# A change to a kernel

A Trainium2 kernel in Tile. Each change is traced through the code before it is run; then its result is given, and at the end why.

## The inputs

From the reference program:

~~~python
D_MODEL = 2048
BATCH = 1
SEQ = 256
DEPTH = 2
N_MIXERS = 2
N_LAYERS_A = (DEPTH + N_MIXERS - 1) // N_MIXERS
N_LAYERS_B = DEPTH // N_MIXERS
CHUNK = 64
EPS = 1e-6
A_HEADS = 8
A_DV = D_MODEL // A_HEADS
A_DK = A_DV // 2
A_QK = A_HEADS * A_DK
A_V = A_HEADS * A_DV
A_IN = 2 * A_QK + 2 * A_V + 4 * A_HEADS
B_EXPAND = 128
B_HEADS = D_MODEL // B_EXPAND
B_DK = B_EXPAND
B_DV = D_MODEL // B_HEADS
B_F = B_HEADS * B_DK
B_V = B_HEADS * B_DV
B_IN = 3 * B_F + 2 * B_V
D_FF = 5504
CONV_W = 3
kernel_name = "hybrid_mlstm_hgrn2_convglu_encoder"
_drawn_inputs = setup_inputs
def setup_inputs(seed: int = 0) -> dict:
    key = jax.random.key(seed)
    ks = jax.random.split(key, 20)
    f32 = jnp.float32
    nrm = lambda k, shape, scale: jax.random.normal(k, shape, f32) * scale
    i_bias = -3.0 + 0.1 * jax.random.normal(ks[0], (N_LAYERS_A, 2, A_HEADS), f32)
    f_bias = jnp.linspace(3.0, 6.0, A_HEADS, dtype=f32) + 0.1 * jax.random.normal(ks[1], (N_LAYERS_A, 2, A_HEADS), f32)
    b_gate = jnp.stack([i_bias[:, 0], f_bias[:, 0], i_bias[:, 1], f_bias[:, 1]], axis=1).reshape(N_LAYERS_A, 4 * A_HEADS)
    return {
        "x": jax.random.normal(ks[2], (BATCH, SEQ, D_MODEL), f32),
        "norm_mix_g": 1.0 + nrm(ks[3], (DEPTH, D_MODEL), 0.02),
        "norm_ffn_g": 1.0 + nrm(ks[4], (DEPTH, D_MODEL), 0.02),
        "mlstm_w_in": nrm(ks[5], (N_LAYERS_A, D_MODEL, A_IN), D_MODEL ** -0.5),
        "mlstm_b_gate": b_gate,
        "mlstm_head_g": 1.0 + nrm(ks[6], (N_LAYERS_A, A_V), 0.02),
        "mlstm_w_out": nrm(ks[7], (N_LAYERS_A, A_V, D_MODEL), A_V ** -0.5),
        "hgrn_w_in": nrm(ks[8], (N_LAYERS_B, D_MODEL, B_IN), D_MODEL ** -0.5),
        "hgrn_lb": nrm(ks[9], (DEPTH, B_F), 0.5),
        "hgrn_head_g": 1.0 + nrm(ks[10], (N_LAYERS_B, B_V), 0.02),
        "hgrn_w_out": nrm(ks[11], (N_LAYERS_B, B_V, D_MODEL), B_V ** -0.5),
        "ffn_w_up": nrm(ks[12], (DEPTH, D_MODEL, 2 * D_FF), D_MODEL ** -0.5),
        "ffn_conv_w": nrm(ks[13], (DEPTH, CONV_W, D_FF), CONV_W ** -0.5),
        "ffn_conv_b": nrm(ks[14], (DEPTH, D_FF), 0.02),
        "ffn_w_down": nrm(ks[15], (DEPTH, D_FF, D_MODEL), D_FF ** -0.5),
        "final_g": 1.0 + nrm(ks[16], (D_MODEL,), 0.02),
    }
def setup_inputs(seed=0):
    import zlib
    import numpy as np
    out = dict(_drawn_inputs(seed))
    spreads = {}
    factors = {'mlstm_head_g': 3.77,
     'hgrn_head_g': 21.318,
     'ffn_conv_b': 3.556,
     'final_g': 8.444,
     'norm_ffn_g': 3.522}
    for name, (base, spread) in spreads.items():
        noise = np.random.default_rng([zlib.crc32(name.encode()), seed]).standard_normal(out[name].shape)
        drawn = base * np.exp(spread * noise) if base else spread * noise
        out[name] = __import__('jax').numpy.asarray(drawn.astype(out[name].dtype))
    for name, factor in factors.items():
        out[name] = (out[name] * factor).astype(out[name].dtype)
    return out
~~~

## The kernel

This version passes the check below. Parts that the changes do not touch are left out, as marked.

~~~python
from contextlib import ExitStack
import numpy as np
import concourse.bass as bass
import concourse.tile as tile
from concourse import mybir
F32 = mybir.dt.float32
F32R = mybir.dt.float32r
I32 = mybir.dt.int32
AF = mybir.ActivationFunctionType
ALU = mybir.AluOpType
PSUM = bass.MemoryType.PSUM
P = 128
T = 256
D = 2048
KT = D // P
FT = 5504 // P
FA = 22
FB = FT - FA
AH = 8
BH = 16
EPS = 1e-6
QSCALE = 128 ** -0.5
BIG = 1.0e4
NEG = -3.0e38
_COLS = [
# ... lines 26 to 32 left out
NPP = _n
STEP = 1.9
SPREAD = 2.4
LOOK = 3
RAW = 3
WB = 4
MORE = 2
MIX = 5
LEAD = 48
TEMP = 3
GATES = 4 * AH
SEVEN = (range(10), range(1, 9)), (range(10), range(1, 8))
FLY = (), (5,), (), ()
FIRST = 7
SPLIT = (0, 1, 6), (0, 1, 6)
END = 3
SCRATCH = 4096
SEVEN_MIX = (2, 4, 6)
QUAD = 32
TMS = (0, 4, 8, 11, 15, 18, 21)
LEVELS = (1, 2, 4, 8, 16, 32, 64)
FINE = 5
C_ID, C_MF, C_MB, C_SUM, C_LV = 0, 128, 384, 640, 768
MASKS = C_LV - C_MF
NCST = C_LV + FINE * QUAD
def trunk_kernel(ctx, tc, xT, x_d, fg_d, pp_d, cst_d, w_gate, w_first, w_aq, w_ak, w_av, w_ao, w_aout, w_ao2,
# ... lines 59 to 61 left out
    keep = ctx.enter_context(tc.tile_pool(name="keep", bufs=1))
    wpool = ctx.enter_context(tc.tile_pool(name="wpool", bufs=1))
    ev = ctx.enter_context(tc.tile_pool(name="ev", bufs=1))
    psm = ctx.enter_context(tc.tile_pool(name="psm", bufs=4, space=PSUM))
    psa = ctx.enter_context(tc.tile_pool(name="psa", bufs=4, space=PSUM))
    pp = keep.tile([P, NPP], F32, name="pp")
    ident = keep.tile([P, P + 32], F32, name="ident")[:, 0:P]
    ones = keep.tile([P, P], F32, name="ones")
    pad = keep.tile([P, 8], F32, name="pad")
    hmx = keep.tile([P, 2], F32, name="mhalf")
    hm = keep.tile([P, 2, D], F32, name="hm")
    def col(name, i):
        o = OFF[name] + i
        return pp[:, o:o + 1]
    def aux(name):
        return psa.tile([P, 512], F32, tag="aux", name=name)
    class Side:
        def __init__(self):
            self.now, self.jobs = 0.0, []
        def push(self, gen):
            self.jobs.append([gen, self.now])
        def step(self, job):
            try:
                job[1] = self.now + (next(job[0]) or STEP)
            except StopIteration:
                self.jobs.remove(job)
        def tick(self, dt):
            self.now += dt
            for job in list(self.jobs):
                if job[1] <= self.now:
                    self.step(job)
        def until(self, ready):
            while not ready():
                assert self.jobs
                for job in list(self.jobs):
                    self.step(job)
        def drain(self):
            self.until(lambda: not self.jobs)
    side, held = Side(), []
    class Chunk:
        def __init__(self, kind, src, nk, x, done, before=None, last=False, swap=(), first=False, paced=False, fixed=False):
            self.last, self.swap, self.first, self.paced, self.fixed = last, swap, first, paced, fixed
            self.kind, self.src, self.nk, self.x, self.done, self.before = kind, src, nk, x, done, before
            self.width = {"fm": 256, "tm": 512, "st": 512}[kind]
    pin = tc.keep_in_program_order
    turns = dict(w=0, t=0)
    def load_raw(src, b0, b1, start=nc.sync.dma_start):
        raw = wpool.tile([P, 2048], F32, tag="raw", bufs=RAW, name="raw")
        start(raw[:, :b1 - b0], src[:, b0:b1])
        return raw
    def split_weights(chunks):
        def parts(r, m, pin=lambda ins: ins, more=None):
            where, bufs = wpool, WB
            if more is not None:
                turns["w"] += 1
                if turns["w"] % 3 == 0:
                    where, bufs = more, MORE
            wh, wl = (where.tile([P, 1024], F32R, tag=n, bufs=bufs, name=n) for n in ("wh", "wl"))
            pin(act.copy(wh[:, :m], r))
            pin(dve.tensor_tensor(wl[:, :m], r, wh[:, :m].bitcast(F32), ALU.subtract))
            return wh, wl
# ... lines 123 to 153 left out
    def temporary(pool_, name):
        ff = pool_.name == "ff"
        return pool_.tile([P, 1536], F32, tag="avc" if ff else name, bufs=TEMP if ff else 2, name=name)
    def split_squares(ch, parts):
        units, raws, kept = (ch.nk + 1) // 2, {}, {}
        side.until(lambda: all(ch.waits))
        def raw(u):
            if u not in raws and u < units:
                n = 1536 if u in ch.stored else min(2048, 1024 * ch.nk - 2048 * u)
                raws[u] = load_raw(ch.src, 2048 * u, 2048 * u + n)
                if u in ch.stored:
                    kept[u] = temporary(ch.pool, "T")
                    nc.sync.dma_start(kept[u], ch.stored[u][:, 0:1536])
                    nc.sync.dma_start(raws[u][:, 1536:2048], ch.stored[u][:, 1536:2048])
            return raws.get(u)
        def combine(u):
            r, T = raw(u), temporary(ch.pool, "T")
            B11, B22, B21, B12 = (r[:, j * 512:(j + 1) * 512] for j in range(4))
            T2, T3, T4 = (T[:, j * 512:(j + 1) * 512] for j in range(3))
            for x, y, out in ((B12, B22, T3), (B12, B11, B12), (B22, B12, T2), (B21, T2, T4)):
                dve.tensor_tensor(out, x, y, ALU.subtract)
            kept[u] = T
        for u in range(units):
            r = raw(u)
            hold = pin if u - 1 in ch.seven and u not in ch.seven else lambda ins: ins
            yield *parts(r[:, 0:1024], 1024, hold, ch.pool), 1
            if u + 1 in ch.seven and u + 1 not in ch.stored:
                combine(u + 1)
            if u in ch.seven:
                yield *parts(kept[u][:, 0:1024], 1024, more=ch.pool), 1
            if 2 * u + 1 < ch.nk:
                yield *parts(r[:, 1024:2048], 1024, hold, ch.pool), 1
            if u in ch.seven:
                yield *parts(kept[u][:, 1024:1536], 512, more=ch.pool), 1
    def banks():
        return [psm.tile([P, 512], F32, tag="mm", name="mm") for _ in range(2)]
    def squares_by_seven(ch, fetch, ready):
        P1, P6, P7, P5 = psm_ = banks() + banks()
        C11, C12, C21, C22 = psa_ = [aux("pc") for _ in range(4)]
        begun = set()
        held.append(ch)
        def product(ps, x, w, stop, pin=lambda ins: ins, bank=None):
            (xh, xl), (wh, wl) = x, w
            bank = bank or id(ps)
            for i, (a, b) in enumerate(((xh, wh), (xh, wl), (xl, wh))):
                pin(pe.matmul(ps, a, b, start=bank not in begun, stop=stop and i == 2))
                begun.add(bank)
        def half(x, t):
            return x[:, t * P:(t + 1) * P], x[:, T + t * P:T + (t + 1) * P]
        def block(p, i):
            return tuple(w[:, i * 512:(i + 1) * 512] for w in p)
        def ending(u0):
            while len(ready) < ch.nk - 2 * u0:
                fetch()
            for t in range(2):
                c, todo, left = (C11, C12, C21, C22)[2 * t:2 * t + 2], [], iter(ready)
                for k in range(2 * u0, ch.nk, 2):
                    p, x0 = next(left)[:2], half(ch.x(k), t)
                    todo += [(0, x0, block(p, 0))]
                    if k + 1 == ch.nk:
                        todo += [(1, x0, block(p, 1))]
                        break
                    q, x1 = next(left)[:2], half(ch.x(k + 1), t)
                    todo += [(1, x1, block(p, 1)), (0, x1, block(q, 0)), (1, x0, block(q, 1))]
                if t:
                    todo.sort(key=lambda o: o[0])
                end = [max(i for i, o in enumerate(todo) if o[0] == j) for j in range(2)]
                tail = [o for o in todo if o[0]] if t else []
                for i, (j, x, w) in enumerate(todo[:len(todo) - len(tail)]):
                    product(c[j], x, w, i == end[j], pin)
                if t:
                    rest, n = psm.tile([P, 512], F32, tag="mm", name="rest"), len(tail) - 1
                    for i, (_, x, w) in enumerate(tail):
                        product(c[1][:, 0:256], x, [v[:, 0:256] for v in w], i == n, pin, id(c[1]))
                    for i, (_, x, w) in enumerate(tail):
                        product(rest[:, 0:256], x, [v[:, 256:512] for v in w], i == n, pin, id(rest))
                    c = (*c, rest)
                ch.half(c, t)
        units, last = (ch.nk + 1) // 2, max(ch.seven)
        alone = max(set(range(units)) - set(ch.seven))
        for u in range(units):
            if ch.last and u == units - END:
                ending(u)
                held.pop()
                return
            fetch()
            p = ready.pop(0)
            end = u == units - 1
            if 2 * u + 1 == ch.nk:
                x = ch.x(2 * u)
                for ps, t, w in ((C11, 0, 0), (C12, 0, 1), (C21, 1, 0), (C22, 1, 1)):
                    product(ps, half(x, t), block(p[:2], w), True)
                side.tick(2.7)
# ... lines 247 to 249 left out
            def products(*them):
                for ps, x, w in them:
                    product(ps, x, w, u == last if ps in psm_ else end)
                    side.tick(0.65)
            def piece():
                fetch()
                q = ready.pop(0)[:2]
                return block(q, 0), block(q, 1)
            B11, B22 = block(p[:2], 0), block(p[:2], 1)
            if u in ch.seven:
                S1, S3, S2, S4 = ch.sums(u)
                products((P1, A11, B11))
                if not end:
                    products((C12, S4, B22))
                T2, T3 = piece()
                products((P6, S2, T2), (P7, S3, T3))
                B21, T1 = piece()
                if not end:
                    products((C11, A12, B21))
                products((P5, S1, T1))
                T4, _ = piece()
                if not end:
                    products((C21, A22, T4))
                if u == last:
# ... lines 274 to 279 left out
            for ps, (x, w), (y, v) in ((C11, (A11, B11), (A12, B21)), (C12, (A11, B12), (A12, B22)),
                                       (C21, (A21, B11), (A22, B21)), (C22, (A21, B12), (A22, B22))):
                product(ps, x, w, False)
                product(ps, y, v, end or ps is C22 and u == alone)
                side.tick(1.3)
        held.pop()
        ch.done(psa_)
    def stream(chunks):
        pieces = split_weights(chunks)
        ready = []
        def fetch():
            p = next(pieces, None)
            if p is not None:
                ready.append(p)
        for _ in range(LOOK):
            fetch()
        for ch in chunks:
# ... lines 297 to 303 left out
            while k < ch.nk:
                fetch()
                wh, wl, n = ready.pop(0)
                if ch.kind == "fm":
                    ops = [(kk, f, part) for kk in range(n) for f in range(2) for part in "hl"]
                    for i in ch.swap:
                        i -= 2 * k
                        if 0 <= i < 2 * n - 1:
                            ops[2 * i + 1:2 * i + 3] = ops[2 * i + 2], ops[2 * i + 1]
                    hold = pin if ch.fixed else lambda ins: ins
                    for kk, f, part in ops:
                        x = ch.x(k + kk)
                        c = kk * ch.width + f * P
                        if part == "h":
                            hold(pe.matmul(ps[f], wh[:, c:c + P], x, start=k + kk == 0, stop=False))
                            continue
# ... lines 320 to 337 left out
    def split(dst, src, gcol, pin=lambda ins: ins):
        pin(act.activation(dst[:, 0:T], src, AF.Copy, scale=gcol))
        pin(dve.scalar_tensor_tensor(dst[:, T:2 * T], src, gcol, dst[:, 0:T].bitcast(F32), ALU.mult, ALU.subtract))
    def fm_sum(mp, ps, dst):
        b = mp.tile([P, T], F32, tag="b", bufs=3, name="b")
        act.copy(b, ps[:, T:2 * T])
        dve.tensor_tensor(dst, ps[:, 0:T], b, ALU.add)
    def fm_scaled(mp, ps, R, dst, scale=None):
        fm_sum(mp, ps, dst)
        if scale is None:
            dve.tensor_tensor(dst, dst, R, ALU.mult)
        else:
            dve.scalar_tensor_tensor(dst, dst, scale, R, ALU.mult, ALU.mult)
    def late(dst, src):
        tc.keep_in_program_order(nc.sync.dma_start(dst, src))
    def aside(dst, src):
        tc.keep_in_program_order(pool.dma_start(dst, src))
    class Norm:
        def __init__(self, gname, goff):
            self.g, self.o = gname, goff
            self.xs, self.rc_, self.R_ = [None] * KT, None, None
        def take(self, k, src, g=None, *pin):
            self.xs[k] = keep.tile([P, 2 * T], F32R, tag=f"xt{k}", name=f"xt{k}")
            split(self.xs[k], src, col(self.g, self.o + k) if g is None else g, *pin)
        def squares(self, c, pin=lambda ins: ins):
            if c == 0:
                self.ss = ev.tile([P, 2, 4], F32, tag="ss8", bufs=2, name="ss8")
            cs = slice(512 * c, 512 * c + 512)
            for t in range(2):
                square(hm[:, t, cs], self.ss[:, t, c:c + 1], pin)
        def total(self, pin=lambda ins: ins):
            ss = self.ss
            pin(dve.tensor_tensor(ss[:, :, 0:2], ss[:, :, 0:2], ss[:, :, 2:4], ALU.add))
            pin(dve.tensor_tensor(ss[:, :, 0:1], ss[:, :, 0:1], ss[:, :, 1:2], ALU.add))
        def add(self, c):
            self.squares(c)
            side.push(self.turn(c))
        def turn(self, c):
            yield 2.5
            while held and not held[-1].rest:
                yield 1.0
            for k0 in (4 * c, 4 * c + 2):
                pz = psm.tile([P, 512], F32, tag="mm", name="pz") if held else aux("pz")
# ... lines 381 to 391 left out
        def finish(self):
            sums = [self.ss[:, t, 0:1] for t in range(2)]
            rc = ev.tile([P, 2], F32, tag="rc", bufs=2, name="rc")
            for t in range(2):
                dve.tensor_scalar(rc[:, t:t + 1], sums[t], 1.0 / D, EPS, ALU.mult, ALU.add)
            pool.tensor_tensor(rc, rc, hmx, ALU.pow)
            self.rc_ = rc
        def spread(self):
            dg = ev.tile([P, T], F32, tag="dg", bufs=1, name="dg")
            for t in range(2):
                dve.tensor_scalar(dg[:, t * P:(t + 1) * P], ident, self.rc_[:, t:t + 1], None, ALU.mult)
            pr = aux("pr")
            for t in range(2):
                pe.matmul(pr[:, t * P:(t + 1) * P], ones[:, 0:P], dg[:, t * P:(t + 1) * P], start=True, stop=True)
            self.R_ = ev.tile([P, T], F32, tag="R", bufs=1, name="R")
            act.copy(self.R_, pr[:, 0:T])
        @property
        def R(self):
            side.until(lambda: self.R_ is not None)
            return self.R_
        @property
        def rc(self):
            side.until(lambda: self.rc_ is not None)
            return self.rc_
        def x(self, k):
            side.until(lambda: self.xs[k] is not None)
            return self.xs[k]
    class FinalNorm:
        def begin(self, mp):
            small = mp.tile([P, 64], F32, name="fss")
            self.ss = small[:, 0:8].rearrange("p (a b) -> p a b", a=2)
            self.rc = small[:, 8:10]
        def load(self):
            self.g = [keep.tile([P, 512], F32, tag=f"xt{c}", name=f"fg{c}") for c in range(4)]
            for c in range(4):
                pool.dma_start(self.g[c], fg_d[:, c * 512:(c + 1) * 512].broadcast_to([P, 512]))
        def add(self, c):
            cs = slice(512 * c, 512 * c + 512)
            for t in range(2):
                square(hm[:, t, cs], self.ss[:, t, c:c + 1])
            side.push(self.scale(c))
        def scale(self, c):
            cs = slice(512 * c, 512 * c + 512)
            yield 3.0
            for t in range(2):
                dve.tensor_tensor(hm[:, t, cs], hm[:, t, cs], self.g[c], ALU.mult)
                yield 2.0
            if c == 1:
                ss = self.ss
                dve.tensor_tensor(ss[:, :, 0:1], ss[:, :, 0:1], ss[:, :, 1:2], ALU.add)
                dve.tensor_scalar(self.rc, ss[:, :, 0], 1.0 / D, EPS, ALU.mult, ALU.add)
        def half(self, ps, t):
            side.drain()
            ss, rc = self.ss[:, t], self.rc[:, t:t + 1]
            dve.tensor_tensor(hm[:, t, 1024:1536], hm[:, t, 1024:1536], ps[0], ALU.add)
            square(hm[:, t, 1024:1536], ss[:, 2:3])
            dve.tensor_scalar(rc, ss[:, 2:3], 1.0 / D, rc, ALU.mult, ALU.add)
            last = keep.tile([P, 512], F32, tag=f"xt{4 + t}", name="fl")
            h = hm[:, t, 1536:2048]
            dve.tensor_tensor(h, h, ps[1], ALU.add)
            m = 256 if t else 512
            dve.scalar_tensor_tensor(last[:, 0:m], h[:, 0:m], 1.0 / D, h[:, 0:m], ALU.mult, ALU.mult, accum_out=ss[:, 3:4])
            dve.tensor_tensor(rc, rc, ss[:, 3:4], ALU.add)
            if t:
                h = h[:, m:512]
                dve.tensor_tensor(h, h, ps[2][:, 0:m], ALU.add)
                dve.scalar_tensor_tensor(last[:, m:512], h, 1.0 / D, h, ALU.mult, ALU.mult, accum_out=ss[:, 2:3])
                dve.tensor_tensor(rc, rc, ss[:, 2:3], ALU.add)
            pool.tensor_tensor(rc, rc, hmx[:, 0:1], ALU.pow)
            pieces = (0, 512), (1024, 1536), (512, 1024), (1536, 2048)
            if t:
# ... lines 463 to 470 left out
    def square(src, total, pin=lambda ins: ins):
        jk = ev.tile([P, 512], F32, tag="jk", bufs=1, name="jk")
        pin(act.activation(jk, src, AF.Square, accum_out=total))
    def head_scale(ss, width):
        rs = ev.tile([P, 2], F32, tag="rs", bufs=6, name="rs")
        dve.tensor_scalar(rs, ss, 1.0 / width, EPS, ALU.mult, ALU.add)
        pool.tensor_tensor(rs, rs, hmx, ALU.pow)
        return rs
    def project(wsrc, nk, x, norm):
        def done(c):
            def f_(ps):
                for t in range(2):
                    h = hm[:, t, 512 * c:512 * c + 512]
                    dve.tensor_tensor(h, h, ps[t], ALU.add)
                if norm is not None:
                    norm.add(c)
            return f_
        return [Chunk("tm", wsrc(c), nk, x, done(c)) for c in range(4)]
    def slot(j, name, more=None):
        where = keep if j < KT else more
        return where.tile([P, 2 * T], F32R, tag=f"yt{j}", name=f"{name}{j}")
    def token_sums(mp, i, a, b, S, last=None):
        m = 384 if last else 512
        sx = mp.tile([P, 2 * m], F32R, tag=f"sx{i}", name="sx")
        for i, (x, y, op) in enumerate(((a[:, P:T], b[:, P:T], ALU.add), (a[:, P:T], a[:, 0:P], ALU.subtract),
                                        (S[:, 0:P], a[:, 0:P], ALU.subtract), (b[:, 0:P], S[:, 2 * P:3 * P], ALU.subtract))):
            dve.tensor_tensor(S[:, i * P:(i + 1) * P], x, y, op)
        act.copy(sx[:, 0:m], S[:, 0:m])
        dve.tensor_tensor(sx[:, m:2 * m], S[:, 0:m], sx[:, 0:m].bitcast(F32), ALU.subtract)
        if last:
            act.copy(last[0], S[:, m:512])
            dve.tensor_tensor(last[1], S[:, m:512], last[0].bitcast(F32), ALU.subtract)
        return [(sx[:, i * P:(i + 1) * P], sx[:, m + i * P:m + (i + 1) * P]) for i in range(m // P)] + ([last] if last else [])
    def pair(src, nk, c0, x, sums, norm, seven):
        def part(t, c):
            o = 512 * (c0 + c)
            return hm[:, t, o:o + 512]
        def mid(ps):
            P1, P6, P7, P5 = ps
            u = ev.tile([P, 512], F32, tag="jk", bufs=1, name="u")
            pin(act.copy(u, P1))
            pin(dve.tensor_tensor(part(0, 0), part(0, 0), P1, ALU.add))
            dve.tensor_tensor(u, u, P6, ALU.add)
            dve.tensor_tensor(part(0, 1), part(0, 1), P5, ALU.add)
            dve.tensor_tensor(part(0, 1), part(0, 1), u, ALU.add)
            dve.tensor_tensor(part(1, 1), part(1, 1), P5, ALU.add)
            dve.tensor_tensor(u, u, P7, ALU.add)
            pool.tensor_tensor(part(1, 0), part(1, 0), u, ALU.add)
            pool.tensor_tensor(part(1, 1), part(1, 1), u, ALU.add)
        def done(ps):
            for c in range(2):
                for t in range(2):
                    h = part(t, c)
                    dve.tensor_tensor(h, h, ps[2 * t + c], ALU.add)
                if norm is not None and c == 0:
                    norm.add(c0)
            if norm is not None:
                side.push(second())
        def second():
            yield 3.0
            norm.add(c0 + 1)
        ch = Chunk("st", src, nk, x, done)
        ch.mid, ch.seven, ch.sums = mid, seven, sums
        ch.stored, ch.waits, ch.pool, ch.ends, ch.rest = {}, (), None, False, False
        return ch
    def prepare(tiles, todo, first, period, finished, start, ahead):
        loaded = []
        def load(i):
            if i < len(todo):
                r = tiles(i)
                for j in range(2):
                    start(r[j], todo[i][0][:, j * 1024:(j + 1) * 1024])
                loaded.append(r)
# ... lines 544 to 564 left out
    def prepare_early(mp, layer, first, period):
        todo, finished = early[layer]
        side.push(prepare(lambda i: [mp.tile([P, 1024], F32, tag=f"p{j}", name="praw") for j in range(2)],
                          todo, first, period, finished, late, False))
    def store(ch, src, u, todo):
        ch.stored[u] = tscr[turns["t"]]
        turns["t"] += 1
        todo.append((src[:, 2048 * u:2048 * (u + 1)], ch.stored[u]))
    def mixed(w, w2, x, norm, close, layer=None):
        c0, _, _, c3 = project(lambda c: w[c // 3], KT, x, norm)
        op, SX, first = ExitStack(), {}, c0.done
        def sums(u):
            side.until(lambda: u in SX)
            return SX[u]
        two = pair(w2, KT, 1, x, sums, norm, SEVEN_MIX)
        if layer is not None:
            for u in SEVEN_MIX:
                store(two, w2, u, early[layer][0])
            two.waits = [early[layer][1]]
        def token():
            for i, u in enumerate(SEVEN_MIX):
                f = temporary(two.pool, "f")
                for j in range(2):
                    y = x(2 * u + j).bitcast(F32)
                    dve.tensor_tensor(f[:, j * T:(j + 1) * T], y[:, 0:T], y[:, T:2 * T], ALU.add)
                SX[u] = token_sums(two.pool, i, f[:, 0:T], f[:, T:2 * T], f[:, 2 * T:4 * T])
                yield 5.0
        def done(ps):
            side.drain()
            close()
            two.pool = op.enter_context(tc.tile_pool(name="op", bufs=1))
            two.pool.tile([P, LEAD], F32, name="lead")
            first(ps)
            side.push(token())
        c0.done, c3.before = done, op.close
        return [c0, two, c3]
    def mlstm(norm, nxt):
        YT = [None] * KT
        H = 64
        stack, startup = ExitStack(), ExitStack()
        masks = stack.enter_context(tc.tile_pool(name="mk", bufs=1)).tile([P, MASKS], F32, name="masks")
        MF, MB, SUM = (masks[:, o - C_MF:o - C_MF + n] for o, n in ((C_MF, 256), (C_MB, 256), (C_SUM, 128)))
        sp = startup.enter_context(tc.tile_pool(name="sp", bufs=1))
        gx = sp.tile([P, KT + KT * T], F32, name="gx")
        wg = sp.tile([P, KT * GATES], F32, name="wg")
        gw = wg.rearrange("p (k c) -> p k c", k=KT)
        hx = gx[:, KT:].rearrange("p (k t) -> p k t", k=KT)
        box = {}
        def load(loaded, follower):
            raws = [keep.tile([P, 512], F32, tag=f"yt{k}", name=f"raw{k}") for k in range(KT)]
            def w(k):
                pin(nc.sync.dma_start(raws[k], w_first[:, k * 512:(k + 1) * 512]))
            def x(q, a, b):
                q.dma_start(gx[:, a:b], xT[:, a:b])
# ... lines 619 to 627 left out
            for b in (0, 2048):
                r = wpool.tile([P, 2048], F32, tag="raw", bufs=RAW, name="raw")
# ... lines 630 to 639 left out
        def first_x(k, pin=None):
            if pin is not None:
                norm.take(k, hx[:, k], gx[:, k:k + 1], pin)
            return norm.xs[k]
        def begin():
            c = stack.enter_context(tc.tile_pool(name="cols", bufs=1))
            box["cc"] = c.tile([P, 2, H], F32, name="cc")
            box["emn"] = c.tile([P, 2, H], F32, name="emn")
            mp = box["mp"] = stack.enter_context(tc.tile_pool(name="ml", bufs=1))
            box["V"] = [mp.tile([P, 2, 2, 258], F32R, name=name) for name in ("Vh", "Vl")]
            for i, v in enumerate(box["V"]):
                for t in range(2):
                    pool.tensor_copy(v[:, t, :, 256:258], pad[:, 4 * i:4 * i + 4].rearrange("p (a b) -> p a b", a=2))
        def gates(gs):
            with tc.tile_pool(name="gt", bufs=1) as gp:
                R = norm.R
                gz = gp.tile([P, T], F32, name="gz")
# ... lines 657 to 660 left out
                xf = gp.tile([H, T], F32, tag="xf", name="xf")
                e = gp.tile([H, T], F32, name="e")
                u = gp.tile([H, T], F32, tag="u", name="u")
                l = gp.tile([H, T], F32, tag="l", name="l")
                lf = gp.tile([H, T], F32, name="lf")
# ... lines 666 to 675 left out
                B = gp.tile([H, T], F32, tag="l", name="B")
# ... lines 677 to 683 left out
                C = gp.tile([H, T + 2], F32, name="C")
                M = gp.tile([H, T + 2], F32, tag="u", name="M")
                m = gp.tile([H, T], F32, tag="xf", name="m")
# ... lines 687 to 693 left out
                def turn():
                    pt = aux("pt")
                    for t in range(2):
                        pe.transpose(pt[:, t * H:(t + 1) * H], C[:, 1 + t * P:1 + (t + 1) * P], ident[0:H, 0:H])
                        pe.transpose(pt[:, P + t * H:P + (t + 1) * H], m[:, t * P:(t + 1) * P], ident[0:H, 0:H])
                    act.copy(box["cc"], pt[:, 0:P].rearrange("p (a b) -> p a b", a=2))
                    act.activation(box["emn"], pt[:, P:2 * P].rearrange("p (a b) -> p a b", a=2), AF.Exp, scale=-1.0)
# ... lines 701 to 707 left out
        def two_parts(ps, name, scale=None):
            z = box["mp"].tile([P, T], F32, tag="qk", bufs=2, name="qk")
            zs = box["mp"].tile([P, 2 * T], F32R, tag=name, bufs=2, name=name)
            fm_scaled(box["mp"], ps, norm.R, z, scale)
            act.copy(zs[:, 0:T], z)
            dve.tensor_tensor(zs[:, T:2 * T], z, zs[:, 0:T].bitcast(F32), ALU.subtract)
            return zs
        def weights(hd):
            mp, cc = box["mp"], box["cc"]
            Mb = mp.tile([P, 2, T], F32, tag="Mb", bufs=2, name="Mb")
            for dr in range(2):
                r = dr * 32 + hd
                pool.dma_start(Mb[:, dr], mscr[r:r + 1].broadcast_to([P, T]))
            W = mp.tile([P, 768], F32, tag="W", bufs=2, name="W")
            for lo, hi, s, dr, t0, mk in segs:
                cs = cc[:, s, dr * 32 + hd:dr * 32 + hd + 1]
                dve.scalar_tensor_tensor(W[:, lo:hi], Mb[:, dr, t0:t0 + hi - lo], cs, mk, ALU.subtract, ALU.max)
            act.activation(W, W, AF.Exp, scale=-1.0)
            return W
        def head(st, j):
# ... lines 728 to 730 left out
            S = aux("S")
# ... lines 732 to 736 left out
            Wh = mp.tile([P, 768], F32R, tag="Wh", bufs=2, name="Wh")
            Wl = mp.tile([P, 768], F32R, tag="Wl", bufs=2, name="Wl")
# ... lines 739 to 741 left out
            y = mp.tile([P, 2, T], F32, tag="y", bufs=2, name="y")
            for t, dr, terms in ((0, 0, ((0, 0),)), (0, 1, ((384, 0), (512, 1))),
# ... lines 744 to 746 left out
                for i, (w, v) in enumerate(parts):
                    pe.matmul(pn[:, 0:258], w, v, start=(i == 0), stop=(i == len(parts) - 1))
                rd = mp.tile([P, 1], F32, tag="rd", bufs=4, name="rd")
                act.activation(rd, pn[:, 256:257], AF.Abs)
# ... lines 751 to 757 left out
            ss = mp.tile([P, 2], F32, tag="ss", bufs=2, name="ss")
            for t in range(2):
                jk = ev.tile([P, 512], F32, tag="jk", bufs=1, name="jk")
                act.activation(jk[:, 0:T], y[:, t], AF.Square, accum_out=ss[:, t:t + 1])
            st["y"][j] = (y, head_scale(ss, 256))
        def finish(st):
            for j in range(2):
                while st["y"][j] is None:
                    yield
                y, rs = st["y"][j]
                pz = aux("pz")
                for t in range(2):
                    dve.scalar_tensor_tensor(y[:, t], y[:, t], rs[:, t:t + 1], st["sg"][:, t, j * T:(j + 1) * T],
                                             ALU.mult, ALU.mult)
                yield
                for t in range(2):
                    for v in range(2):
                        pe.transpose(pz[:, v * T + t * P:v * T + (t + 1) * P], y[:, t, v * P:(v + 1) * P], ident)
                for v in range(2):
                    i = 2 * (2 * st["pr"] + j) + v
                    YT[i] = slot(i, "ya")
                    split(YT[i], pz[:, v * T:(v + 1) * T], col("a_head_g", i))
                yield
        chunks = []
        for pr in range(AH // 2):
            st = dict(pr=pr, y=[None, None], W=[None, None])
            def done_v(ps, pin=lambda ins: ins, st=st):
                Vh, Vl = box["V"]
                for t in range(2):
                    v, sc = ps[t].rearrange("p (a b) -> p a b", a=2), norm.rc[:, t:t + 1]
                    pin(act.activation(Vh[:, t, :, 0:256], v, AF.Copy, scale=sc))
                    pin(dve.scalar_tensor_tensor(Vl[:, t, :, 0:256], v, sc, Vh[:, t, :, 0:256].bitcast(F32),
                                                 ALU.mult, ALU.subtract))
                st["V"] = (Vh, Vl)
            def done_q(ps, st=st):
                st["q"] = [two_parts(ps[j], "q", QSCALE) for j in range(2)]
                for j in range(2):
                    st["W"][j] = weights(2 * st["pr"] + j)
            def done_k(ps, st=st):
                st["k"] = [two_parts(ps[j], "k") for j in range(2)]
                for j in range(2):
                    side.push(head(st, j))
            def done_o(ps, st=st):
                sg = box["mp"].tile([P, 2, 512], F32, tag="sg", bufs=1, name="sg")
                for t in range(2):
                    act.activation(sg[:, t], ps[t], AF.Sigmoid, scale=norm.rc[:, t:t + 1])
                st["sg"] = sg
                side.push(finish(st))
            def gate():
                pin(dve.tensor_tensor(gw, gw, gx[:, 0:KT].unsqueeze(2).broadcast_to([P, KT, GATES]), ALU.mult))
            def sums():
                for c in range(4):
                    norm.squares(c, pin)
                norm.total(pin)
            def done_first(ps, done_v=done_v):
                pq = aux("pq")
                for k in range(KT):
                    o = k % 4 * GATES
                    pin(pe.matmul(pq[o:o + GATES, 0:T], gw[:, k], hx[:, k], start=k < 4, stop=k >= KT - 4))
                startup.close()
                begin()
                gs = box["mp"].tile([P, 768], F32, tag="W", bufs=2, name="gs")[:, 0:T]
                act.copy(gs, pq[:, 0:T])
                norm.finish()
                done_v(ps, note)
                side.push(start(gs))
                prepare_early(box["mp"], 0, 62.0, 25.0)
            last = {}
            def note(ins):
                last[ins.ins.engine] = ins.ins.name
                return pin(ins)
            def behind_v(ins):
                tc.add_manual_dep(ins.ins, last[ins.ins.engine],
                                  mybir.DependencyInfo(mybir.DependencyClass.NoSync, mybir.DependencyReason.DATA),
                                  reason="order")
                return ins
            def start(gs):
                yield 6.0
                norm.spread()
                yield 1.0
                gates(gs)
            if pr == 0:
                chunks.append(Chunk("tm", w_first, KT, first_x, done_first, first=True))
                chunks[0].load, chunks[0].gate, chunks[0].sums, chunks[0].behind_v = load, gate, sums, behind_v
            else:
                chunks.append(Chunk("tm", w_av[pr - 1], KT, norm.x, done_v, paced=True))
            chunks.append(Chunk("fm", w_aq[pr], KT, norm.x, done_q, swap=((), (2,), (1,), (2,))[pr], paced=pr > 0))
            chunks.append(Chunk("fm", w_ak[pr], KT, norm.x, done_k, paced=pr > 0))
            chunks.append(Chunk("tm", w_ao[pr], KT, norm.x, done_o, paced=pr > 0))
        def yx(k):
            side.until(lambda: YT[k] is not None)
            return YT[k]
        return chunks + mixed(w_aout, w_ao2, yx, nxt, stack.close)
    def hgrn(norm, nxt):
        YT = [None] * KT
        stack = ExitStack()
        box = {}
        def begin():
            mp = box["mp"] = stack.enter_context(tc.tile_pool(name="hg", bufs=1))
            box["lv"] = mp.tile([P, 2 * P], F32, name="lv")
            late(box["lv"][:, 0:FINE * QUAD], cst_d[:, C_LV:])
            prepare_early(mp, 1, 30.0, 38.0)
            box["turn"] = 0
            lb = box["lb"] = mp.tile([P, KT], F32, name="lb")
            oml = box["oml"] = mp.tile([P, KT], F32, name="oml")
            t0 = mp.tile([P, 2, KT], F32, name="t0")
            t1 = mp.tile([P, KT], F32, name="t1")
            raw = pp[:, OFF["lb"]:OFF["lb"] + 2 * KT].rearrange("p (a b) -> p a b", a=2)
            dve.tensor_tensor(t1, raw[:, 0], raw[:, 1], ALU.max)
            for i in range(2):
                dve.tensor_tensor(t0[:, i], raw[:, i], t1, ALU.subtract)
# ... lines 869 to 876 left out
        def blocks(z, h):
            return bass.AP(z.tensor, z.offset, [list(z.ap[0]), [640, 2], [2 * h, T // (2 * h)], [T + h, 2], [1, h]])
        def gview(g, n, h):
            return bass.AP(g.tensor, g.offset + 1, [list(g.ap[0]), [n, 2], [2, n // 2], [n - 1, 2], [0, h]])
        def take(hd, what, ps):
            mp = box["mp"]
            st = heads[hd]
            if what == 0:
                st["q"] = mp.tile([P, T], F32, tag="q", bufs=2, name="q")
                fm_scaled(mp, ps, norm.R, st["q"], box["oml"][:, hd:hd + 1])
                st["QK"] = mp.tile([P, 1280], F32, tag="QK", bufs=2, name="QK")
                st["G"] = mp.tile([P, 768], F32, tag="G0", bufs=2, name="G")
# ... lines 889 to 891 left out
            KZ, QZ, G = st["QK"][:, 0:512], st["QK"][:, 640:1152], st["G"]
            z = mp.tile([P, T], F32, tag="z", bufs=2, name="z")
# ... lines 894 to 902 left out
            else:
                st["ks"] = mp.tile([P, T], F32, tag="ks", bufs=2, name="ks")
                pool.tensor_tensor(st["ks"], KZ[:, 0:T], KZ[:, T:2 * T], ALU.add)
                side.push(head(hd))
        def head(hd):
            mp = box["mp"]
            st = heads[hd]
            while hd and "done" not in heads[hd - 1]:
                yield 0.3
            QK = st["QK"]
            KZ, QZ = QK[:, 0:640], QK[:, 640:1280]
            q, ks, G = st["q"], st["ks"], st["G"]
            AT = mp.tile([P, 4, P], F32, tag="AT", bufs=2, name="AT")
            AD = mp.tile([P, 2, QUAD], F32, tag="AD", bufs=2, name="AD")
            def gather(h):
                i = box["turn"] % (4 + MIX)
                box["turn"] += 1
                if i < 4:
                    m = keep.tile([P, 2, T], F32, tag=f"yt{KT - 4 + i}", name=f"kq{i}")
                else:
                    m = mp.tile([P, 2, T], F32, tag="kq", bufs=MIX, name="kq")
                act.copy(m, blocks(QK, h))
                return m[:, 0], m[:, 1]
            def product(pd, k, q, n, at):
                for b in range(8):
                    o, c, t = b % 4 * QUAD, b // 4 * pd.shape[1] // 2, at(b)
                    c += t % P if pd.shape[1] == T else 0
                    pe.matmul(pd[o:o + QUAD, c:c + n], k[:, b * QUAD:(b + 1) * QUAD], q[:, t:t + n], start=True, stop=True)
            def both(ps):
                return ps.rearrange("p (a b) -> p a b", a=2)
# ... lines 933 to 937 left out
            for li, h in enumerate(LEVELS):
                two, by = blocks(QK, h), gview(G, n, h)
                for j in range(2):
                    dve.tensor_tensor(two[:, j], two[:, j], by[:, j], ALU.mult)
                if h < 64:
                    ms.append(gather(2 * h))
                    n //= 2
                    G2 = mp.tile([P, 3 * n], F32, tag=f"G{h}", bufs=2, name="G2")
                    pool.tensor_tensor(G2, G[:, 0:6 * n:2], G[:, 1:6 * n:2], ALU.mult)
                    G = G2
# ... lines 948 to 972 left out
            y = mp.tile([P, T], F32, tag="y", bufs=4, name="y")
            ss = mp.tile([P, 2], F32, tag="ss", bufs=2, name="ss")
# ... lines 975 to 979 left out
            for t in range(2):
                jk = ev.tile([P, 512], F32, tag="jk", bufs=1, name="jk")
                act.activation(jk[:, 0:P], y[:, t * P:(t + 1) * P], AF.Square, accum_out=ss[:, t:t + 1])
            st["y"] = (y, head_scale(ss, 128))
        def finish(qd, four):
            for j in range(4):
                hd = 4 * qd + j
                while "y" not in heads[hd]:
                    yield
                y, rs = heads[hd]["y"]
                for t in range(2):
                    c = slice(t * P, (t + 1) * P)
                    dve.scalar_tensor_tensor(y[:, c], y[:, c], rs[:, t:t + 1], four["sg"][:, t, j * P:(j + 1) * P],
                                             ALU.mult, ALU.mult)
                yield
                pz = aux("pz")
                for t in range(2):
                    c = slice(t * P, (t + 1) * P)
                    pe.transpose(pz[:, c], y[:, c], ident)
                YT[hd] = slot(hd, "yb")
                split(YT[hd], pz[:, 0:T], col("b_head_g", hd))
        heads = [dict() for _ in range(BH)]
        chunks, vs, gs, fs = [], [], [], []
        for qd in range(BH // 4):
            four = dict()
            def done_v(ps, four=four):
                four["V"] = box["mp"].tile([P, 2, 512], F32, tag="V", bufs=1, name="V")
                for t in range(2):
                    act.activation(four["V"][:, t], ps[t], AF.Copy, scale=norm.rc[:, t:t + 1])
            def done_g(ps, four=four, qd=qd):
                sg = four["sg"] = box["mp"].tile([P, 2, 512], F32, tag="sg", bufs=1, name="sg")
                for t in range(2):
                    act.activation(sg[:, t], ps[t], AF.Sigmoid, scale=norm.rc[:, t:t + 1])
                    dve.scalar_tensor_tensor(sg[:, t], ps[t], norm.rc[:, t:t + 1], sg[:, t], ALU.mult, ALU.mult)
                side.push(finish(qd, four))
# ... lines 1015 to 1017 left out
                def done_i(ps, i=i, qd=qd):
                    for f in range(2):
                        r = 2 * i + f
                        take(4 * qd + r // 3, r % 3, ps[f])
# ... lines 1022 to 1031 left out
        def yx(k):
            side.until(lambda: YT[k] is not None)
            return YT[k]
        return chunks + mixed(w_bout, w_bo2, yx, nxt, stack.close, 1)
    def ffn(layer, norm, nxt):
        stack = ExitStack()
        ending = isinstance(nxt, FinalNorm)
        box = {}
        chunks, pairs, lists = [], [], []
        def begin():
            box["mp"] = stack.enter_context(tc.tile_pool(name="ff", bufs=1))
            box["mp"].tile([P, LEAD], F32, name="lead")
            for ch in pairs:
                ch.pool = box["mp"]
            if ending:
                nxt.begin(box["mp"])
        def done_up(f, i, GT, SX, seven, end):
            def go(ps):
# ... lines 1050 to 1052 left out
                else:
                    avc = mp.tile([P, 1024], F32, tag=("wh", "wl")[end + 2], bufs=MORE, name="avc")
# ... lines 1055 to 1058 left out
                def rest():
                    av = avc[:, 0:2 * T].rearrange("p (a b) -> p a b", a=2)
                    dve.tensor_tensor(av, av, R.unsqueeze(1).broadcast_to([P, 2, T]), ALU.mult)
                    yield 0.65
                    cw = [col("conv_w", (layer * 3 + w) * FT + f) for w in range(3)]
                    act.activation(c, a, AF.Identity, bias=col("conv_b", layer * FT + f), scale=cw[1])
                    dve.scalar_tensor_tensor(c[:, 1:T], a[:, 0:T - 1], cw[0], c[:, 1:T], ALU.mult, ALU.add)
                    yield 0.65
# ... lines 1067 to 1073 left out
                    dve.tensor_tensor(g[:, T:2 * T], c, g[:, 0:T].bitcast(F32), ALU.subtract)
                    GT.append(g)
                    if i % 2 and i // 2 in seven:
                        yield 1.3
                        n = seven.index(i // 2)
                        z = GT[i - 1][:, P:T], GT[i - 1][:, T + P:2 * T]
                        SX[i // 2] = token_sums(mp, n, box["c"], c, avc[:, 0:2 * T], z)
# ... lines 1081 to 1087 left out
        for part, (f0, nf) in enumerate(((0, FA), (FA, FB))):
            GT, SX, todo, finished, seven = [], {}, [], [], SEVEN[layer][part]
            lists.append((todo, finished))
            def prep(todo=todo, finished=finished, nf=nf):
                if not pairs[0].pool:
                    begin()
                side.push(prepare(lambda i: [box["mp"].tile([P, 1024], F32, tag=("wh", "wl")[i % 2], bufs=MORE, name="praw")
                                             for _ in range(2)],
                                  todo, 18.0, (nf * 10.4 - 26.0) / len(todo) - 2.5, finished, aside, True))
            for i in range(nf):
                chunks.append(Chunk("fm", w_up[layer, f0 + i], KT, norm.x, done_up(f0 + i, i, GT, SX, seven, i - nf),
                                    prep if i == 0 else None,
                                    swap=(0, 2) if part and i == 0 else (3,) if f0 + i == 1 else (), paced=True,
                                    fixed=part + i > 0))
            def two(src, c0, norm, seven, fly, shares, GT=GT, SX=SX, nf=nf):
                def x(k):
                    side.until(lambda: len(GT) > k)
                    return GT[k]
                def sums(u):
                    side.until(lambda: u in SX)
                    return SX[u]
                ch = pair(src, nf, c0, x, sums, norm, seven)
                ch.waits, left = [], [u for u in seven if u not in fly]
                for n, (todo, finished) in zip(shares, [early[layer]] + lists):
                    for u in left[:n]:
                        store(ch, src, u, todo)
                    if n:
                        ch.waits.append(finished)
                    left = left[n:]
                assert not left
                pairs.append(ch)
                return ch
            w0, w1 = w_d0[layer][:, f0 * 1024:(f0 + nf) * 1024], w_d3[layer] if part else w_d1[layer]
            fly = FLY[2 * layer + part]
            n = len(seven) - len(fly)
            chunks.append(two(w0, 0, nxt if part else None, seven, fly, (0, 0, n) if part else (FIRST, n - FIRST)))
            chunks.append(two(w1, 2, nxt if part and not ending else None, seven, fly, SPLIT[layer] if part else (0, n)))
            if part:
                chunks[-1].last = ending
                if ending:
                    chunks[-2].before, chunks[-1].half = nxt.load, nxt.half
                else:
                    chunks[-1].ends = True
        return chunks, stack.close
    pool.memset(ones, 1.0)
    pool.memset(hmx, -0.5)
# ... lines 1134 to 1141 left out
    chunks = mlstm(n0, n1)
# ... lines 1143 to 1146 left out
    def swap():
        close0()
        b()
# ... lines 1150 to 1155 left out
def _cols(w, width):
    K, N = w.shape
    v = w.reshape(K // P, P, N // width, width).transpose(2, 1, 0, 3)
    return np.ascontiguousarray(v).reshape(N // width, P, (K // P) * width)
def _pcol(v):
    return np.asarray(v).reshape(-1, P).T
# ... lines 1162 to 1174 left out
def layout(x, norm_mix_g, norm_ffn_g, mlstm_w_in, mlstm_b_gate, mlstm_head_g, mlstm_w_out, hgrn_w_in, hgrn_lb,
           hgrn_head_g, hgrn_w_out, ffn_w_up, ffn_conv_w, ffn_conv_b, ffn_w_down, final_g):
    A = np.asarray
# ... lines 1178 to 1182 left out
    def squares(v):
        m = len(v) // 2
        w = v[:2 * m].reshape(m, 2, P, 2, 512)
        w = np.stack([w[:, 0, :, 0], w[:, 1, :, 1], w[:, 1, :, 0], w[:, 0, :, 1]], axis=2)
        w = w.transpose(1, 0, 2, 3).reshape(P, m * 2048)
        return np.ascontiguousarray(np.concatenate([w, v[2 * m:].transpose(1, 0, 2, 3).reshape(P, -1)], axis=1))
    def outer(w):
        return np.ascontiguousarray(_cols(w, 512)[[0, 3]]), squares(w.reshape(KT, P, 4, 512)[:, :, 1:3])
# ... lines 1191 to 1214 left out
def build(nc, ins, out_shape=(2, P, D), **kw):
    ap = {k: nc.dram_tensor("in_" + k, a.shape, mybir.dt.from_np(a.dtype), kind="ExternalInput").ap()
          for k, a in ins.items()}
    out = nc.dram_tensor("out", out_shape, F32, kind="ExternalOutput").ap()
    mscr = nc.dram_tensor("mscr", (64, T), F32, kind="Internal").ap()
    tscr = nc.dram_tensor("tscr", (len(SEVEN_MIX) + 2 * sum(len(s) for layer in SEVEN for s in layer), P, 2048), F32, kind="Internal").ap()
    with tile.TileContext(nc, schedule_with_timeline_sim=True) as tc:
        with ExitStack() as ctx:
            trunk_kernel(ctx, tc, ap["xT"], ap["x"], ap["fg"], ap["pp"], ap["cst"], ap["w_gate"], ap["w_first"],
                         ap["w_aq"], ap["w_ak"], ap["w_av"],
                         ap["w_ao"], ap["w_aout"], ap["w_ao2"], ap["w_bq"], ap["w_bv"], ap["w_bg"],
                         ap["w_bout"], ap["w_bo2"], ap["w_up"], ap["w_d0"], ap["w_d1"], ap["w_d3"], out, mscr, tscr, **kw)
def kernel(**inputs):
    import concourse.bacc as bacc
    from concourse.bass_utils import run_bass_kernel_spmd
    ins = layout(**inputs)
    nc = bacc.Bacc("TRN2", target_bir_lowering=False, num_devices=1, dynamic_dma_scratch_size=SCRATCH)
    build(nc, ins)
    r = run_bass_kernel_spmd(nc, [{"in_" + k: a for k, a in ins.items()}], core_ids=[0])
    got = r.results[0]["out"]
    return np.ascontiguousarray(got).reshape(1, T, D)
~~~

## The check

Each version is built for the chip and then run in the instruction-level simulator with its race detector on. The run must end, and the outputs must be finite and agree with the reference within bounds. A version can fail by a data race, a semaphore race, a deadlock, NaN or inf, wrong values, a read of memory that it has not written, or a refusal by the build. The simulator fills memory that was never written with NaN and refuses most reads of bytes that still belong to an earlier tile. Tile gives a tile its slot at its first write; tiles of one tag take their slots in the order in which the code first writes them, while other ready work may be reordered; a deadlock over slots is found when the kernel is built. The race detector takes semaphore waits and drains, with what follows from them, as order. Queue order serves between TensorE's matmuls and transposes, except in the row-tile case below; on another engine it does not order a compute instruction's write after an earlier compute instruction's read, whatever the distance. It also counts as data races, when nothing orders them, two engines on one PSUM bank and 32-partition quadrant, reads included; two matmuls from different row tiles of one tiling mode into one bank and quadrant; and two Pool instructions in which different Q7 cores both read or both write the same 16 partitions, the cores being counted from each operand's start partition. A wait on an engine's compute instruction covers its earlier compute instructions. Most reads of SBUF or PSUM bytes last written under another tensor's name are refused, padding included.

## Change 1, to the kernel above

~~~diff
--- before.py
+++ after.py
@@ -41,10 +41,10 @@
 LEAD = 48
 TEMP = 3
 GATES = 4 * AH
-SEVEN = (range(10), range(1, 9)), (range(10), range(1, 8))
-FLY = (), (5,), (), ()
-FIRST = 7
-SPLIT = (0, 1, 6), (0, 1, 6)
+SEVEN = (range(10), range(9)), (range(10), range(8))
+FLY = ((), ()), ((5,), ()), ((), ()), ((), ())
+FIRST = 9, 10
+SPLIT = (0, 3, 6), (0, 4, 4)
 END = 3
 SCRATCH = 4096
 SEVEN_MIX = (2, 4, 6)
@@ -821,7 +821,7 @@
                 norm.finish()
                 done_v(ps, note)
                 side.push(start(gs))
-                prepare_early(box["mp"], 0, 62.0, 25.0)
+                prepare_early(box["mp"], 0, 55.0, 19.0)
             last = {}
             def note(ins):
                 last[ins.ins.engine] = ins.ins.name
@@ -856,7 +856,7 @@
             mp = box["mp"] = stack.enter_context(tc.tile_pool(name="hg", bufs=1))
             box["lv"] = mp.tile([P, 2 * P], F32, name="lv")
             late(box["lv"][:, 0:FINE * QUAD], cst_d[:, C_LV:])
-            prepare_early(mp, 1, 30.0, 38.0)
+            prepare_early(mp, 1, 30.0, 27.0)
             box["turn"] = 0
             lb = box["lb"] = mp.tile([P, KT], F32, name="lb")
             oml = box["oml"] = mp.tile([P, KT], F32, name="oml")
@@ -1119,9 +1119,10 @@
                 return ch
             w0, w1 = w_d0[layer][:, f0 * 1024:(f0 + nf) * 1024], w_d3[layer] if part else w_d1[layer]
             fly = FLY[2 * layer + part]
-            n = len(seven) - len(fly)
-            chunks.append(two(w0, 0, nxt if part else None, seven, fly, (0, 0, n) if part else (FIRST, n - FIRST)))
-            chunks.append(two(w1, 2, nxt if part and not ending else None, seven, fly, SPLIT[layer] if part else (0, n)))
+            m, n = (len(seven) - len(f) for f in fly)
+            early_ = FIRST[layer]
+            chunks.append(two(w0, 0, nxt if part else None, seven, fly[0], (0, 0, m) if part else (early_, m - early_)))
+            chunks.append(two(w1, 2, nxt if part and not ending else None, seven, fly[1], SPLIT[layer] if part else (0, n)))
             if part:
                 chunks[-1].last = ending
                 if ending:
~~~

### Trace

1. The diff, hunk by hunk.
   - Constants: `SEVEN` part 1 becomes `range(9)` (layer 0) and `range(8)` (layer 1), so unit 0 joins the seven-product units. `FLY` holds a pair per part, `FIRST` is a pair, and `SPLIT` has new shares. Touched: `tscr` slots, tags `sx{n}` and `avc`, and the order in which the PSUM `aux`/`mm` banks are begun.
   - `prepare_early(box["mp"], 0, 55.0, 19.0)`: pacing of side work in pool "ml".
   - `prepare_early(mp, 1, 30.0, 27.0)`: the same in pool "hg".
   - `ffn`: `m, n` from `fly`, then the shares of both `two(...)` calls.

2. Do the shares satisfy `assert not left`?
   - Layer 0, part 0: m = n = 10. w0 takes (9, 1) and w1 takes (0, 10).
   - Layer 0, part 1: nine units. `fly[0] = (5,)`, so m = 8 and w0 takes (0, 0, 8). n = 9 and w1 takes (0, 3, 6).
   - Layer 1, part 0: w0 takes (10, 0) and w1 takes (0, 10).
   - Layer 1, part 1: m = n = 8. w0 takes (0, 0, 8) and w1 takes (0, 4, 4).
   
   Every sum equals its count, so `left` ends empty. `zip` has `early[layer]` plus one list in part 0 and two in part 1, enough for each tuple.

3. Does `tscr` overflow? Its first dimension is 3 + 2·(10+9+10+8) = 77. Stores: layer 0 makes 10+10+8+9 = 37, layer 1 makes 10+10+8+8 = 36, and the mixed pair with `layer` given makes 3. That is 76, so index 75 is the highest. In bounds.

4. Can a wait in `split_squares` never be met? `side.until(lambda: all(ch.waits))` needs each `finished` list to become true. A list joins `ch.waits` only `if n:`, so the share of 0 in (10, 0) adds none. `lists[0]` now has 1+10+3 = 14 jobs in layer 0 and 0+10+4 = 14 in layer 1; `lists[1]` has 8+6 = 14 and 8+4 = 12. None is empty, so the division by `len(todo)` is safe. Early work has 9 jobs for layer 0 and 3+10 = 13 for layer 1, and `side.drain()` in `mixed.done` runs them out before `close()`. The body of `prepare` is partly left out; the printed lines show only changed counts and pacing.

5. Is unit 0 in `seven` fed with stored data? `combine` runs only for `u + 1`, so unit 0 must be in `ch.stored`. No `fly` contains 0, hence `store(ch, src, 0, todo)` is called and `raw(0)` sets `kept[0]` with columns 0:1536, while columns 1536:2048 of `raws[0]` come from `ch.stored[0]`. Four pieces are yielded, and `squares_by_seven` pops one and calls `piece()` three times. The flown unit 5 is combined when u = 4. Counts match.

6. Do the token sums agree? In part 1, i = 1 now gives `n = seven.index(0) = 0`, writing `sx0`; the ninth unit of layer 0 writes `sx8`. Part 0 already uses `sx0` to `sx9`, and its pairs are issued before part 1's sums. `z` covers `GT[2u][:, P:T]` and `[T+P:2T]`, the second token half of the even k. The seven branch uses A11, A12, A22 and the sums, not A21, so that overwrite is harmless for units listed in `seven`; units 8 to 10 of layer 1 are not listed.

7. Temporaries: `kept[0]` in part 1 takes a slot of tag `avc` (three slots) while the last up-projection runs. The selecting condition in `done_up` is partly left out. Each earlier `avc` user has its accumulators written before this point, and `kept[0]` is read by `parts`, which does not depend on a later `avc`. No cycle appears in the printed lines.

8. PSUM, ordinary pairs. Which units write C22? In the seven branch the products are P1, C12, P6, P7, C11, P5 and C21. C22 is written only in the plain branch, the odd branch and `ending`.
   - Part 0: plain unit 10 writes all 512 columns of C22, with start because its id is not in `begun`.
   - Layer 0, part 1: unit 9 begins it over 512 columns and odd unit 10 (k = 20, nk = 21) stops it.
   - Layer 1, part 1, w0: units 8 and 9 are plain and unit 10 is odd.
   
   In each, C22 is fully written before `ch.done(psa_)` reads it.

9. PSUM, the last pair (layer 1, part 1, w1; `last = ending`). nk = 21 gives 11 units, and `ch.last and u == units - END` fires at u = 8.
   - Before the change, `seven` was 1 to 7, so unit 0 was plain: `(C22, (A21, B12), (A22, B22))` wrote all 512 columns of C22 and put its id in `begun`.
   - After it, `seven` is 0 to 7. First trip u = 0: P1, C12, P6, P7, C11, P5, C21. Middle trip u = 4: the same seven. Trip u = 7 is `last` and writes the same banks. Lines 274 to 279, run there, are left out; no printed line has C22 as a product of a seven unit, and `mid` takes only P1, P6, P7, P5.
   - At u = 8 `ending(8)` runs with C22 not yet begun.

10. What does `ending(8)` write into C22? For t = 1, c starts as (C21, C22). `tail` holds every entry with j = 1. The main loop covers only j = 0, that is C21. Then `product(c[1][:, 0:256], ..., id(c[1]))` starts C22 on columns 0:256 only, and `product(rest[:, 0:256], ...)` puts the products for output columns 256:512 into the separate bank `rest`. Tail count: units 8 and 9 give two entries each and odd unit 10 gives one, five in all, none of them touching C22 columns 256:512.
    
    The start flag at i = 0 does not help: by the Trainium skill's PSUM page, a `first_mm` matmul clears has-written bits over the bank and leaves the bytes it does not write holding old data.

11. Who reads those columns? `ch.half(c, t)` calls `FinalNorm.half` with `ps = (C21, C22, rest)`. There `h = hm[:, t, 1536:2048]` is 512 wide, and `dve.tensor_tensor(h, h, ps[1], ALU.add)` reads C22 columns 0:512. The later `dve.tensor_tensor(h, h, ps[2][:, 0:m], ALU.add)` adds `rest` to the upper 256 columns on top. So columns 256:512 of this C22 tile (1024 bytes in each partition) are read without a write under its name. C22 is a tile of tag `aux` with four rotating slots, used before by other tiles such as `pr`, `pt`, `pz` and earlier `pc`, so the bytes hold an earlier tile's data. That breaks the check's rule on reads.

12. Is t = 0 affected too? For t = 0 `todo` is not cut: C12 gets full 512-wide products and was begun by `S4, B22`. C11 and C21 are full width as well. Only C22 has the gap.

13. Weighing. Shares, scratch slots, waits, sums and temporaries close on the printed lines, with the timing of partly hidden side jobs a minor uncertainty. The gap in C22 does not depend on schedule: with every unit before 8 in `seven`, nothing printed fills columns 256:512 before the read in `half`. The forecast is a refused read of bytes belonging to an earlier tile, late in the run, at the final norm's second token half.

Verdict before the run: it reads memory that it has not written, or goes out of bounds (chance of passing: 5 in 100).

### Result

The version read memory that it had not written, or went out of bounds.

~~~text
RuntimeError: Attempt to read data for psum tensor pc_23714 (id: 500) accessed memory that's potentially conflicting with
  - pc_23257 (line 77, 
~~~

## Trying a fix

Steps 9 to 11 found this fault: `pc_23714` matches their C22, and `pc_23257` likely names its slot's earlier tile; the message is cut after "line 77,". A repair must stop the add of `ps[1]` at the tail's width; `rest` already supplies the other 256 columns.

~~~diff
--- before.py
+++ after.py
@@ -449,6 +449,6 @@
             last = keep.tile([P, 512], F32, tag=f"xt{4 + t}", name="fl")
             h = hm[:, t, 1536:2048]
-            dve.tensor_tensor(h, h, ps[1], ALU.add)
             m = 256 if t else 512
+            dve.tensor_tensor(h[:, 0:m], h[:, 0:m], ps[1][:, 0:m], ALU.add)
             dve.scalar_tensor_tensor(last[:, 0:m], h[:, 0:m], 1.0 / D, h[:, 0:m], ALU.mult, ALU.mult, accum_out=ss[:, 3:4])
             dve.tensor_tensor(rc, rc, ss[:, 3:4], ALU.add)
~~~

For t = 1 the add reads only C22 columns 0:256, which the tail writes; columns 256:512 receive `rest`, and no unit before 8 adds anything to them in C22. For t = 0, m stays 512. No tile, bank or count changes. The remaining risk is a second fault behind this one, from the repaced side work or the left-out lines; the run had already reached the last pair, so a pass is likely. Chance of passing: 88 in 100.

The patched version passed the check.

The run confirms that the narrowed add lets this version pass; the patched version was not run on a chip. The patch cures the fault and gives up no part of the change and no overlap. "A repair must stop the add" is too strong: sending the tail's products at full width into C22, with the add of `rest` left out, would also supply the missing columns. "no unit before 8 adds anything" to them rests partly on left-out lines. No second place to mend shows.

## Why change 1 failed

The deciding rule is the check's: most reads of bytes last written under another tensor's name are refused, and the add of `ps[1]` is such a read. Before the change, plain unit 0 filled C22 over its full width in this pair and so protected the read in `FinalNorm.half`. A chip would be harmed: the Trainium skill's PSUM page says `first_mm` clears bits, not data, so stale sums would be added to `hm` (not run).

The trace in hindsight. The forecast was right, by the true cause. Steps 9 to 11 decided it, and they hold. Steps 4, 7 and 9 rested partly on left-out lines of `prepare`, `done_up` and `squares_by_seven`. The result bears out step 9's reading of the hidden lines; the patched version's pass settles the shares and waits in the simulator.

To carry over. When a change moves which loop trips take a branch, list for each accumulator which columns the trips still write, and compare them with the columns that each later read takes.
